# A change to a kernel

A Trainium2 kernel in Tile. Each change is traced through the code before it is run; then its result is given, and at the end why.

## The inputs

From the reference program:

~~~python
D_MODEL = 1024
BATCH = 1
SEQ = 2048
DEPTH = 1
DEC_BATCH = 1
DEC_SEQ = 64
PAST_LEN = 1024
CHUNK = 64
D_MIX = D_MODEL
HEAD_DIM = 64
D_ATTN = D_MIX // 2
D_CMLP = D_MIX - D_ATTN
N_HEADS = D_ATTN // HEAD_DIM
N_KV_HEADS = 2
GQA_GROUP = N_HEADS // N_KV_HEADS
D_KV = N_KV_HEADS * HEAD_DIM
WINDOW = 128
N_PREV_CHUNKS = WINDOW // CHUNK
ROPE_DIM = HEAD_DIM // 4
ROPE_THETA = 500000.0
CMLP_BLOCK = 128
CMLP_GROUP_DIM = 64
CMLP_GROUPS = D_CMLP // CMLP_GROUP_DIM
D_IN = D_ATTN + 2 * D_KV + 2 * D_CMLP
D_FF = ((-(-8 * D_MODEL // 3) + 255) // 256) * 256
ALPHA = (2 * DEPTH) ** 0.25
BETA = (8 * DEPTH) ** -0.25
LN_EPS = 1e-5
NEG_INF = -1e30
kernel_name = "hybrid_swa_sink_chunk_gmlp_stream_step"
_first_inputs = setup_inputs
_narrow_inputs = setup_inputs
~~~

The reference program's inputs, by name, type and shape:

~~~text
x_prompt: float32 [1, 2048, 1024]
x_sample: float32 [1, 64, 1024]
cache_win_k: float32 [1, 1, 128, 2, 64]
cache_win_v: float32 [1, 1, 128, 2, 64]
w_in: float32 [1, 1024, 1792]
ln_v_g: float32 [1, 512]
ln_v_b: float32 [1, 512]
attn_sinks: float32 [1, 8]
w_spatial: float32 [1, 8, 128, 128]
b_spatial: float32 [1, 8, 128]
norm_attn_g: float32 [1, 512]
norm_cmlp_g: float32 [1, 512]
w_out: float32 [1, 1024, 1024]
ln1_g: float32 [1, 1024]
ln1_b: float32 [1, 1024]
w_gate_up: float32 [1, 1024, 5632]
w_down: float32 [1, 2816, 1024]
ln2_g: float32 [1, 1024]
ln2_b: float32 [1, 1024]
~~~

## The kernel

This version passes the check below. Parts that the changes do not touch are left out, as marked.

~~~python
from contextlib import ExitStack
import concourse.bass as bass
import concourse.tile as tile
from concourse import mybir
from concourse._compat import with_exitstack
from concourse.masks import make_identity
F32 = mybir.dt.float32
F32R = mybir.dt.float32r
AF = mybir.ActivationFunctionType
ALU = mybir.AluOpType
AX = mybir.AxisListType
PSUM = bass.MemoryType.PSUM
DRAM = bass.MemoryType.DRAM
P = 128
D = 1024
KD = D // P
NP = 16
NT = 17
SEQ = 2048
DEC = 64
TOK = SEQ + DEC
DFF = 2816
NFF = DFF // P
ALPHA = 2.0 ** 0.25
EPS = 1e-5
GRP = {"A": (0, 512), "B": (512, 256), "C": (768, 512), "D": (1280, 512)}
NB = 4
TB = (512, 512, 512, 576)
NHX = TB[-1] // 2
TILES = tuple(tuple(range(4 * b, 4 * b + (5 if b == NB - 1 else 4))) for b in range(NB))
def rows(t):
    return P if t < NP else DEC
@with_exitstack
def hybrid_step(ctx: ExitStack, tc: tile.TileContext, x_prompt, x_sample, xT_prompt, xT_sample, cache_kT, cache_v, w_in,
                ln_v_g, ln_v_b, sinks, w_spatialT, vecs, w_out, w_gate_up, w_down, ln2_g, ln2_b, rope,
                y_prompt, y_sample, wk_p, wv_p, nk_s, nv_s, nvm_s):
    nc = tc.nc
    ctx.enter_context(tc.manual_schedule())
    x_prompt, x_sample = x_prompt[0], x_sample[0]
    cache_v = cache_v[0, 0]
    w_in, w_out, w_down = w_in[0], w_out[0], w_down[0]
    y_prompt, y_sample = y_prompt[0], y_sample[0]
    def x_rows(t):
        return x_prompt[t * P:(t + 1) * P] if t < NP else x_sample
    const = ctx.enter_context(tc.tile_pool(name="const", bufs=1))
    dram = ctx.enter_context(tc.tile_pool(name="dram", bufs=1, space=DRAM))
    const.tile([P, 24], F32, name="pad")
    edge = ctx.enter_context(tc.tile_pool(name="edge", bufs=1, side="right"))
    edge.tile([P, 24], F32, name="edge")
    wpool = ExitStack()
    wp = wpool.enter_context(tc.tile_pool(name="wp", bufs=14, side="right"))
    cat_d = [dram.tile([P, KD, P], F32, name=f"cat_d{t}") for t in range(NT)]
    h_d = [dram.tile([P, KD, TB[b]], F32, name=f"h_d{b}") for b in range(NB)]
    hy_d = [dram.tile([P, D], F32, name=f"hy_d{t}") for t in range(NT)]
    ident = const.tile([P, P], F32, name="ident")
    make_identity(nc, ident)
    neg_half = const.tile([P, 1], F32, name="neg_half")
    nc.gpsimd.memset(neg_half, -0.5)
    ps1 = ctx.enter_context(tc.tile_pool(name="ps1", bufs=2, space=PSUM))
    warm = const.tile([P, 1], F32, name="warm")
    rstd_a = const.tile([P, NT], F32, name="rstd_a")
    vecT = const.tile([P, 32], F32, name="vecT")
    def rstd(out, var, m, pool):
        e = pool.tile([P, 1], F32, name="rs_e", tag="rs_e", bufs=4)
        nc.vector.tensor_scalar(e[:m], var, EPS, None, op0=ALU.add)
        nc.gpsimd.tensor_tensor(out=out, in0=e[:m], in1=neg_half[:m], op=ALU.pow)
    m1 = ExitStack()
    mp = m1.enter_context(tc.tile_pool(name="mp", bufs=2))
    def raw_tile(name):
        return mp.tile([P, 512], F32, name=name, tag="raw", bufs=4)
    PE, PP, PS, VR = 2, 2, 1, 3
    vv_t = {}
    x_t, xT, w_hl = {}, {}, {}
    def load_x(t):
        src = xT_prompt[t] if t < NP else xT_sample
        for h in range(2):
            x_t[t, h] = raw_tile("x").rearrange("p (k q) -> p k q", q=P)[:, :, :rows(t)]
            nc.sync.dma_start(out=x_t[t, h], in_=src[:, 4 * h:4 * h + 4])
    def split(hi, lo, src, on=None):
        nc.scalar.copy(hi, src)
        (on or nc.vector).tensor_tensor(out=lo, in0=src, in1=hi.bitcast(F32), op=ALU.subtract)
    w_raw = {}
    def step(g, k0):
        return 1 if g == "D" or (g == "A" and k0 == 0) else 1024 // GRP[g][1]
    def load_w(g):
        c0, n = GRP[g]
        kk = 2048 // n
        for k0 in range(0, KD, kk):
            st = step(g, k0)
            big = wp.tile([P, kk, n], F32, name=f"w{g}{k0}r", tag="W") if g != "D" else None
            for j in range(0, kk, st):
                raw = raw_tile("wraw").rearrange("p (k c) -> p k c", c=n) if g == "D" else big[:, j:j + st]
                nc.sync.dma_start(
                    out=raw, in_=w_in[(k0 + j) * P:(k0 + j + st) * P, c0:c0 + n].rearrange("(k p) c -> p k c", p=P))
                w_raw[g, k0 + j] = raw
            if g == "D":
                split_w(g, k0)
    def split_w(g, k0):
        n = GRP[g][1]
        kk = 2048 // n
        st = step(g, k0)
        hi = wp.tile([P, kk, n], F32R, name=f"w{g}{k0}h", tag="W")
        lo = wp.tile([P, kk, n], F32R, name=f"w{g}{k0}l", tag="W")
        for j in range(0, kk, st):
            split(hi[:, j:j + st], lo[:, j:j + st], w_raw.pop((g, k0 + j)))
            for i in range(st):
                w_hl[g, k0 + j + i] = (hi[:, j + i], lo[:, j + i])
    def xT_half(t, h):
        m = rows(t)
        hi = mp.tile([P, 4, P], F32R, name="xh", tag="xh", bufs=4)
        lo = mp.tile([P, 4, P], F32R, name="xl", tag="xl", bufs=4)
        split(hi[:, :, :m], lo[:, :, :m], x_t.pop((t, h)), nc.gpsimd if t > 1 else None)
        for j in range(4):
            xT[t, 4 * h + j] = (hi[:, j, :m], lo[:, j, :m])
    def mm3(out, parts):
        n = len(parts)
        for i, ((ah, al), (bh, bl)) in enumerate(parts):
            nc.tensor.matmul(out, ah, bh, start=(i == 0), stop=False)
            nc.tensor.matmul(out, ah, bl, start=False, stop=False)
            nc.tensor.matmul(out, al, bh, start=False, stop=(i == n - 1))
    def proj(t, g):
        n = GRP[g][1]
        pj = ps1.tile([P, 512], F32, name="pj", tag="pj")
        mm3(pj[:rows(t), :n], [(xT[t, k], w_hl[g, k]) for k in range(KD)])
        return pj
    qk_t, vd, uu, vm, kb, qT = {}, {}, {}, {}, {}, {}
    begun = {}
    def go(f, *a):
        g = begun.pop((f, a), None) or f(*a)
        if next(g, "end") is None:
            begun[f, a] = g
    def do_A(t):
        m = rows(t)
        pj = proj(t, "A")
        qk = qk_t[t] = (mp.tile([P, 2, 512], F32, name="qk", tag="uu", bufs=2).rearrange("p a b -> p (a b)")[:, :640] if t == 1 else
                        mp.tile([P, 640], F32, name="qk", tag="qk", bufs=1))
        yield
        nc.scalar.copy(qk[:m, 0:512].rearrange("p (j g d) -> p g j d", j=4, g=2),
                       pj[:m].rearrange("p (g j d) -> p g j d", g=2, j=4))
    def split_v(t, src, m):
        v = vd[t] = mp.tile([P, 2, 2, 64], F32R, name="vd", tag="vd", bufs=4)
        split(v[:m, :, 0], v[:m, :, 1], src.rearrange("p (g d) -> p g d", g=2))
    def key_buf(t):
        if t not in kb:
            kb[t] = mp.tile([P, 2, 2, 2 * P], F32R, name="kb", tag="kb", bufs=2)
        return kb[t]
    def do_B(t):
        m = rows(t)
# ... lines 149 to 155 left out
        t1 = mp.tile([P, 10, 16], F32, name="rt1", tag="rt1", bufs=1)
        t2 = mp.tile([P, 10, 16], F32, name="rt2", tag="rt2", bufs=1)
# ... lines 158 to 162 left out
        if t >= NP - 1:
            ko, vo = (wk_p, wv_p) if t < NP else (nk_s, nv_s)
            nc.gpsimd.dma_start(out=ko[0, 0], in_=qk[:m, 512:640].rearrange("p (g d) -> p g d", g=2))
            v = mp.tile([P, 512], F32, name="v", tag="vr", bufs=VR)[:, :P]
            nc.vector.tensor_copy(v[:m], pj[:m, 128:256])
            nc.gpsimd.dma_start(out=vo[0, 0], in_=v[:m].rearrange("p (g d) -> p g d", g=2))
    def qk_T(t):
        m = rows(t)
        qk = qk_t[t]
        pq = ps1.tile([P, 4, P], F32, name="qTp", tag="x", bufs=6)
        for j in range(4):
            nc.tensor.transpose(pq[:, j, :m], qk[:m, j * P:(j + 1) * P], ident[:m, :m])
        pk = ps1.tile([P, P], F32, name="kTp", tag="x", bufs=6)
        nc.tensor.transpose(pk[:, :m], qk[:m, 512:640], ident[:m, :m])
        yield
        q = qT[t] = mp.tile([P, 2, 2, 4, 64], F32R, name="qT", tag="qT", bufs=1)
# ... lines 179 to 190 left out
    def split_k(t, cols, src):
        k = key_buf(t)
        for g in range(2):
            own, other = slice(64 * g, 64 * g + 64), slice(64 - 64 * g, 128 - 64 * g)
            nc.scalar.copy(k[own, g, 0, cols], src[own])
            nc.scalar.copy(k[other, g, 0, cols], src[own])
            for half in (own, other):
                nc.vector.tensor_tensor(out=k[half, g, 1, cols], in0=src[own], in1=k[own, g, 0, cols].bitcast(F32), op=ALU.subtract)
    v_t = {}
    def do_C(t):
        m = rows(t)
        pj = proj(t, "C")
        pr = t // 2
        if pr not in uu:
            uu[pr] = mp.tile([P, 2, 512], F32, name="uu", tag="uu", bufs=2)
            vm[pr] = mp.tile([P, 2, 512], F32, name="vm", tag="vm", bufs=1)
        yield
        nc.scalar.activation(uu[pr][:m, t % 2], pj[:m], AF.Gelu_apprx_tanh)
    def do_D(t):
        m = rows(t)
        pj = proj(t, "D")
        yield
        v = mp.tile([P, 512], F32, name="vr", tag="vr", bufs=VR)
        nc.scalar.activation(v[:m], pj[:m], AF.Gelu_apprx_tanh)
        v_t[t] = v
    def norm_vm(t):
        m, v = rows(t), v_t.pop(t)
        st = mp.tile([P, 6], F32, name="vst", tag="vst", bufs=2)
        nc.vector.bn_stats(st[:m], v[:m])
        mv = mp.tile([P, 2], F32, name="vmv", tag="vmv", bufs=2)
        nc.vector.bn_aggr(mv[:m], st[:m])
        rs = mp.tile([P, 1], F32, name="vrs", tag="vrs", bufs=2)
# ... lines 223 to 229 left out
    def gate(pr, h):
# ... lines 231 to 233 left out
        pg = ps1.tile([P, 4, 2, 64], F32, name="pg", tag="x", bufs=6)
# ... lines 235 to 243 left out
    def gate_norm(pr):
# ... lines 245 to 248 left out
        for i, t in enumerate(ts_):
            sq = mp.tile([P, 512], F32, name="sq", tag="vr", bufs=VR)
            ss = mp.tile([P, 1], F32, name="css", tag="css", bufs=2)
            nc.scalar.activation(sq[:m], co[:m, i], AF.Square, accum_out=ss[:m])
            nc.vector.tensor_scalar(ss[:m], ss[:m], 1.0 / 512, None, op0=ALU.mult)
            rs = mp.tile([P, 1], F32, name="crs", tag="crs", bufs=2)
            rstd(rs[:m], ss[:m], m, mp)
            nc.vector.tensor_scalar(co[:m, i], co[:m, i], rs[:m], None, op0=ALU.mult)
    def gate_T(t):
        m, i = rows(t), t % 2
        co = co_t[t // 2]
        pc = ps1.tile([P, 4, P], F32, name="pc", tag="x", bufs=6)
        for j in range(4):
            nc.tensor.transpose(pc[:, j, :m], co[:m, i, j * P:(j + 1) * P], ident[:m, :m])
        yield
        cc = mp.tile([P, 4, P], F32, name="cc", tag="cat", bufs=3)
        nc.vector.tensor_copy(cc[:, :, :m], pc[:, :, :m])
        nc.sync.dma_start(out=cat_d[t][:, 4:8, :m], in_=cc[:, :, :m])
    co_t = {}
    soft, pe_t, pT_t, o_t, ca_t, sqr_t = {}, {}, {}, {}, {}, {}
    def spans(t):
        lo = 0 if t > 0 else P
        return (lo, 192), ((192 if t > 0 else 256, 384) if t < NP else None)
    def attn_S(t, g):
        kq = key_buf(t)
# ... lines 274 to 277 left out
        for p in range(2):
            s_ = ss[p] = ps1.tile([P, 384], F32, name="S", tag="x", bufs=6)
            for e, (c0, c1) in enumerate(both):
                q = qT[t][:, g, e, 2 * p:2 * p + 2].rearrange("p j q -> p (j q)")
                for part in range(2):
                    nc.tensor.matmul(s_[:, c0:c1], q, kq[:, g, part, c0 - P * e:c1 - P * e], start=(part == 0), stop=(part == 1))
        yield
        mx = mp.tile([P, 4], F32, name="mx", tag="mx", bufs=2)
        for p in range(2):
            s_ = ss[p]
            if t > 0 and odd:
                nc.vector.tensor_reduce(out=mx[:, 2 * p:2 * p + 2], in_=s_.rearrange("p (e c) -> p e c", e=2), op=ALU.max, axis=AX.X)
            else:
                for e, sp in enumerate(both):
                    nc.vector.tensor_reduce(out=mx[:, 2 * p + e:2 * p + e + 1], in_=s_[:, sp[0]:sp[1]], op=ALU.max, axis=AX.X)
        nm = mp.tile([P, 4], F32, name="nm", tag="nm", bufs=2)
        dd = mp.tile([P, 4], F32, name="dd", tag="dd", bufs=2)
# ... lines 295 to 297 left out
        es = mp.tile([P, 4], F32, name="es", tag="es", bufs=2)
        den = mp.tile([P, 4], F32, name="den", tag="den", bufs=2)
        pe = mp.tile([P, 2, 384], F32, name="pe", tag="pe", bufs=PE)
        nc.scalar.activation(es[:, sl], dd[:, sl], AF.Exp)
        for p in range(2):
            for e, sp in enumerate(both):
                i = 2 * p + e
                nc.scalar.activation(pe[:, p, sp[0]:sp[1]], ss[p][:, sp[0]:sp[1]], AF.Exp, scale=0.125,
                                     bias=nm[:, i:i + 1], accum_out=den[:, i:i + 1])
        soft[t, g] = es, den, pe
    def attn_N(t, g):
        es, den, pe = soft.pop((t, g))
        (e0, e1), odd = spans(t)
        both = ((e0, e1), odd) if odd else ((e0, e1),)
        sl = slice(0, 4) if odd else slice(0, 4, 2)
        nc.vector.tensor_tensor(out=den[:, sl], in0=den[:, sl], in1=es[:, sl], op=ALU.add)
        nc.vector.reciprocal(out=den[:, sl], in_=den[:, sl])
        for p in range(2):
            for e, sp in enumerate(both):
                i = 2 * p + e
                nc.vector.tensor_scalar(pe[:, p, sp[0]:sp[1]], pe[:, p, sp[0]:sp[1]], den[:, i:i + 1], None, op0=ALU.mult)
        pe_t[t, g] = pe
    def attn_T(t, g):
        pe = pe_t.pop((t, g))
        (e0, e1), odd = spans(t)
        mid = (P, 256) if (t > 0 and odd) else (P, 192)
        w = mid[1] - mid[0]
        hi, lo = (mp.tile([P, 2, 2, P], F32R, name=f"pT{s}", tag="pp", bufs=PP) for s in "hl")
        st = mp.tile([P, 2, 2, P], F32R, name="pTs", tag="ps", bufs=PS)
        whole = ps1.tile([P, 2, 2, P], F32, name="pTp", tag="x", bufs=6)
        halves = ps1.tile([P, 2, P], F32, name="pTp", tag="x", bufs=6)
# ... lines 329 to 344 left out
    def dup_v(t):
        vv = vv_t[t] = mp.tile([P, 2, 2, P], F32R, name="vv", tag="vv", bufs=1)
        for e, v in enumerate((vd[t], vd[t - 1]) if 0 < t < NP else (vd[t],)):
            for half in (slice(0, 64), slice(64, P)):
                nc.gpsimd.tensor_copy(vv[half, e].rearrange("p g d -> p (g d)"),
                                      v[64 * e:64 * e + 64].rearrange("p g s d -> p (g s d)"))
    def attn_PV(t, g):
        hi, lo, st = pT_t.pop((t, g))
        prev = vd[t - 1 if t < NP else "c"] if t > 0 else None
        o_t[t, g] = []
        for e in range(2 if spans(t)[1] else 1):
            o = ps1.tile([P, 2, 2, 64], F32, name=f"o{e}", tag="x", bufs=6)
            o_t[t, g].append(o)
            mm = []
            if e or t > 0:
                v = (vd[t] if e else prev)[:, g].rearrange("p s d -> p (s d)")
                mm = [(v, hi[:, e]), (v, lo[:, e])]
            if not e or t > 0:
                mm.append((vv_t[t][:, e, g], st[:, e]))
            for i, (v, x) in enumerate(mm):
                nc.tensor.matmul(o.rearrange("p a b q -> p (a b q)"), v, x, start=(i == 0), stop=(i == len(mm) - 1))
    def attn_O(t, g):
        os_ = o_t.pop((t, g))
        if g == 0:
            ca_t[t] = mp.tile([P, 4, P], F32, name="ca", tag="cat", bufs=3)
        ca = ca_t[t]
        sq = mp.tile([P, 512], F32, name="osq", tag="vr", bufs=VR)
        for e, o in enumerate(os_):
            rest = sq[0:64, 256 * e:256 * e + 256].rearrange("p (a b q) -> p a b q", a=2, b=2)
            nc.scalar.copy(rest, o[64:P])
# ... lines 375 to 378 left out
        if g == 0:
            return
        m = rows(t)
        sq = sq.rearrange("p (c q) -> p c q", c=4)[:, :, :m]
        nc.scalar.activation(sq, ca[:, :, :m], AF.Square)
        sr = sqr_t[t] = mp.tile([P, P], F32, name="sr", tag="sr", bufs=1)
        nc.vector.tensor_reduce(out=sr[:, :m], in_=sq.rearrange("p c q -> p q c"), op=ALU.add, axis=AX.X)
    def attn_end(t):
        m = rows(t)
        ca = ca_t.pop(t)
        nc.sync.dma_start(out=cat_d[t][:, 0:4, :m], in_=ca[:, :, :m])
        yield
        pr = ps1.tile([P, 2], F32, name="prm", tag="x", bufs=6)
        nc.tensor.matmul(pr[:m], sqr_t.pop(t)[:, :m], rms_w, start=True, stop=True)
        yield
        ms = mp.tile([P, 1], F32, name="ams", tag="ams", bufs=2)
        nc.vector.tensor_copy(ms[:m], pr[:m, 0:1])
        rstd(rstd_a[:m, t:t + 1], ms[:m], m, mp)
# ... lines 397 to 399 left out
    rms_w = mp.tile([P, 2], F32, name="rms_w", tag="rms_w", bufs=1)
# ... lines 401 to 403 left out
    sk = mp.tile([P, 8], F32, name="sk", tag="sk", bufs=1)
    nc.sync.dma_start(out=sk, in_=sinks[0:1, :].to_broadcast([P, 8]))
    rope_sb = mp.tile([P, NT, 32], F32, name="rope_sb", tag="rope", bufs=1)
    nc.sync.dma_start(out=rope_sb, in_=rope)
    split_w("A", 0)
    load_w("B")
    load_w("C")
    xT_half(1, 1)
    lnv_g = mp.tile([P, 512], F32, name="lnv_g", tag="lnv_g", bufs=1)
    nc.sync.dma_start(out=lnv_g, in_=ln_v_g[0:1, :].to_broadcast([P, 512]))
    xT_half(0, 1)
    split_w("A", 4)
    nsink = mp.tile([P, 2, 4], F32, name="nsink", tag="nsink", bufs=1)
    for r in range(2):
        rs_ = slice(64 * r, 64 * r + 64)
        for e in range(2):
            nc.vector.tensor_scalar(nsink[rs_, :, e::2], sk[rs_].rearrange("a (g p r) -> a g p r", g=2, p=2)[:, :, :, r],
                                    -1.0, None, op0=ALU.mult)
    go(do_A, 0)
    go(do_A, 1)
    nc.scalar.copy(warm, neg_half)
    wsT = mp.tile([P, 8, P], F32, name="wsT", tag="wsT", bufs=1)
    nc.sync.dma_start(out=wsT, in_=w_spatialT)
    nc.sync.dma_start(out=vecT, in_=vecs)
    split_w("B", 0)
    go(do_B, 0)
# ... lines 430 to 471 left out
    lnv_b = mp.tile([P, 512], F32, name="lnv_b", tag="lnv_b", bufs=1)
    nc.sync.dma_start(out=lnv_b, in_=ln_v_b[0:1, :].to_broadcast([P, 512]))
    go(attn_T, 0, 1)
    go(attn_O, 0, 0)
# ... lines 476 to 488 left out
    def cache_tile():
        ck = raw_tile("ck")[:, :P]
        nc.sync.dma_start(out=ck, in_=cache_kT)
        split_k(NP, slice(0, P), ck)
        cv = raw_tile("cv")[:, :P]
        nc.sync.dma_start(out=cv.rearrange("p (g d) -> p g d", g=2), in_=cache_v)
        split_v("c", cv, P)
    wo, wo_raw = {}, {}
    def load_wo(hf, n):
        for j in range(4):
            raw = raw_tile("woraw")
            nc.sync.dma_start(out=raw, in_=w_out[(4 * hf + j) * P:(4 * hf + j + 1) * P, n * 512:(n + 1) * 512])
            wo_raw[hf, n, j] = raw
    wo_hl = {}
    def split_wo(hf, n, js):
        if js[0] == 0:
            wo_hl[hf, n] = [wp.tile([P, 4, 512], F32R, name=f"wo{hf}{n}{s}", tag="W") for s in "hl"]
        hi, lo = wo_hl[hf, n]
        for j in js:
            split(hi[:, j], lo[:, j], wo_raw.pop((hf, n, j)), nc.gpsimd if j > 1 else None)
            wo[n, 4 * hf + j] = (hi[:, j], lo[:, j])
    cat_t, xr_t, po_t = {}, {}, {}
    def m2_load(t):
        m = rows(t)
        s = wp.tile([P, 2, D], F32, name="catx", tag="W")
        nc.sync.dma_start(out=s[:, 0].rearrange("p (k q) -> p k q", q=P)[:, :, :m], in_=cat_d[t][:, :, :m])
        nc.sync.dma_start(out=s[:m, 1], in_=x_rows(t))
        cat_t[t] = s
    def m2_split(t, ks=range(KD)):
        m = rows(t)
        s = cat_t[t][:, 0].rearrange("p (k q) -> p k q", q=P)
        if ks[0] == 0:
            xr_t[t] = wp.tile([P, 2, KD, P], F32R, name="cathl", tag="W")
        c = xr_t[t]
        for k in ks:
            gcol = vecT[:, 8 + k:9 + k]
            nc.scalar.activation(c[:, 0, k, :m], s[:, k, :m], AF.Copy, scale=gcol)
            nc.vector.scalar_tensor_tensor(out=c[:, 1, k, :m], in0=s[:, k, :m], scalar=gcol,
                                           in1=c[:, 0, k, :m].bitcast(F32), op0=ALU.mult, op1=ALU.subtract)
    def m2_mm(t, n):
        m = rows(t)
        c = xr_t[t]
        po = po_t[t, n] = [ps1.tile([P, 512], F32, name=f"po{h}", tag="x", bufs=6) for h in range(2)]
        for h in range(2):
            mm3(po[h][:m], [((c[:, 0, k, :m], c[:, 1, k, :m]), wo[n, k]) for k in range(4 * h, 4 * h + 4)])
    def m2_add(t, n):
        m = rows(t)
        ts_ = cat_t[t][:m, 1, n * 512:(n + 1) * 512]
        po = po_t.pop((t, n))
        nc.scalar.activation(ts_, ts_, AF.Copy, scale=ALPHA)
        nc.vector.scalar_tensor_tensor(out=ts_, in0=po[0][:m], scalar=rstd_a[:m, t:t + 1], in1=ts_, op0=ALU.mult, op1=ALU.add)
        nc.vector.tensor_tensor(out=ts_, in0=po[1][:m], in1=ts_, op=ALU.add)
    def m2_ln(t):
        m = rows(t)
        tt = cat_t[t][:, 1]
        st = const.tile([P, 2, 6], F32, name="hst", tag="hst", bufs=2)
        for n in range(2):
            nc.vector.bn_stats(st[:m, n], tt[:m, n * 512:(n + 1) * 512])
        mv = const.tile([P, 2], F32, name="hmv", tag="hmv", bufs=2)
        nc.vector.bn_aggr(mv[:m], st[:m])
        rs = const.tile([P, 1], F32, name="hrs", tag="hrs", bufs=2)
        rstd(rs[:m], mv[:m, 1:2], m, const)
        nc.vector.scalar_tensor_tensor(out=tt[:m], in0=tt[:m], scalar=mv[:m, 0:1], in1=gb_t[0][:m], op0=ALU.subtract, op1=ALU.mult)
        nc.vector.scalar_tensor_tensor(out=tt[:m], in0=tt[:m], scalar=rs[:m], in1=gb_t[1][:m], op0=ALU.mult, op1=ALU.add)
    gb_t = {}
    def m2_gains():
        for v in range(2):
            gb_t[v] = f1.tile([P, KD, P], F32, name="gb", tag="raw", bufs=4).rearrange("p k q -> p (k q)")
            for h in range(2):
                pt = ps1.tile([P, 4, P], F32, name="gbp", tag="pj")
                for j in range(4):
                    c = 16 + 8 * v + 4 * h + j
                    nc.tensor.transpose(pt[:, j], vecT[:, c:c + 1].to_broadcast([P, P]), ident)
                nc.scalar.activation(gb_t[v][:, h * 512:(h + 1) * 512], pt.rearrange("p j q -> p (j q)"), AF.Copy, scale=ALPHA)
    def m2_T(t):
# ... lines 564 to 566 left out
        if t == NT - 1:
            hT = f1.tile([P, KD, DEC], F32, name="hT", tag="hraw", bufs=4)
        for h in range(2):
            pt = ps1.tile([P, 4, P], F32, name="hTp", tag="pj")
# ... lines 571 to 575 left out
        o = (t - 4 * b) * P
        nc.scalar.dma_start(out=h_d[b][:, :, o:o + m], in_=hT[:, :, :m])
        nc.scalar.dma_start(out=hy_d[t][:m], in_=tt[:m])
        del cat_t[t]
    forms = {}
    def prep_steps(b):
        t = {}
        n = TB[b] // 2
        def half_tile(name, bufs):
            return f1.tile([P, 2 * NHX], F32, name=name, tag=name, bufs=bufs)[:, :2 * n].rearrange("p (k t) -> p k t", k=2)
        def load(key, kk, kh, sh):
            t[key, kk] = half_tile("hraw", 4)
            k0 = 4 * kh + 2 * kk
            nc.sync.dma_start(out=t[key, kk], in_=h_d[b][:, k0:k0 + 2, sh * n:(sh + 1) * n])
        def sub(out, x, y, kk):
            if (out, kk) not in t:
                t[out, kk] = half_tile("hsum", 2)
            nc.gpsimd.tensor_tensor(out=t[out, kk], in0=t[x, kk], in1=t[y, kk], op=ALU.subtract)
        def put(prod, key, kk):
            if kk == 0:
                forms[b, prod] = f1.tile([P, 8 * NHX], F32R, name=f"hf{prod}", tag=f"hf{prod}", bufs=1)[:, :8 * n].rearrange(
                    "p (s k t) -> p s k t", s=2, k=4)
            o = forms[b, prod][:, :, 2 * kk:2 * kk + 2]
            split(o[:, 0], o[:, 1], t[key, kk])
        for at_, fn, *args in (
                (-19, load, "b11", 0, 0), (-19, load, "b12", 0, 1), (-15, sub, "t", "b12", "b11"), (-7, put, 1, "b11"),
                (-5, put, 5, "t"), (-5, load, "b22", 1, 1), (-4, sub, "t", "b22", "t"), (-1, put, 6, "t"),
                (-4, sub, "b12", "b22", "b12"), (-2, put, 7, "b12"), (-1, load, "b21", 1, 0), (1, put, 2, "b21"),
                (0, sub, "t", "b21", "t"), (2, put, 4, "t"), (4, put, 3, "b22")):
            for kk in range(2):
                a = args if fn is load else args + [kk]
                if fn is load:
                    a = [args[0], kk] + args[1:]
                yield at_ + kk, lambda fn=fn, a=a: fn(*a)
    gu_raw, gu_src, wf = {}, {}, {}
    early, slabs = True, {}
    def slab(kind, n, make_):
        if not slabs.get(kind):
            t = make_()
            slabs[kind] = [t[:, i] for i in range(n)]
        return slabs[kind].pop(0)
    def slab_form():
        return slab("form", 2, lambda: wp.tile([P, 2, 2, 4, P], F32R, name="wf", tag="W"))
    def slab_piece(key):
        tag = "hraw" if key == 7 else "hsum"
        return f1.tile([P, 4, P], F32, name="wsum", tag=tag, bufs=4 if tag == "hraw" else 2)
    def load_gu(b, i):
        for w in range(2):
            raw = f1.tile([P, KD, P], F32, name="guraw", tag="raw", bufs=4)
            nc.sync.dma_start(out=raw, in_=w_gate_up[w, i])
            gu_raw[b, i, w] = raw
    def sources(b, i):
        g, u = gu_raw.pop((b, i, 0)), gu_raw.pop((b, i, 1))
        gu_src[b, i] = {1: g[:, 0:4], 2: g[:, 4:8], 4: u[:, 4:8], "u0": u[:, 0:4]}
    def sums(b, i, keys=(5, 6, 7)):
        src = gu_src[b, i]
        for key, x, y, op in ((5, "u0", 4, ALU.add), (6, 5, 1, ALU.subtract), (7, 1, "u0", ALU.subtract)):
            if key in keys:
                src[key] = slab_piece(key) if early else f2.tile([P, 4, P], F32, name="wsum", tag="wsum", bufs=3)
                nc.gpsimd.tensor_tensor(out=src[key], in0=src[x], in1=src[y], op=op)
    def form(b, i, prod):
        f = (slab_form if early else lambda: f2.tile([P, 2, 4, P], F32R, name="wf", tag="wf", bufs=7))()
        src = gu_src[b, i][prod]
        split(f[:, 0], f[:, 1], src, nc.gpsimd if prod in (1, 2) and made > EARLY else None)
        wf[b, i, prod] = f
        if prod == 6:
            if not early:
                gu_src[b, i][3] = src
                nc.gpsimd.tensor_tensor(out=src, in0=gu_src[b, i][2], in1=src, op=ALU.subtract)
        elif (b, i, prod) == (0, 0, 4):
            src = gu_src[b, i][3] = f2.tile([P, 4, P], F32, name="wsum", tag="wsum", bufs=3)
            for x, y, op in (("u0", 4, ALU.add), (3, 1, ALU.subtract), (2, 3, ALU.subtract)):
                nc.gpsimd.tensor_tensor(out=src, in0=gu_src[b, i][x], in1=gu_src[b, i][y], op=op)
    ff, acc, part = {}, {}, {}
    def tmp(name):
        if early:
            return slab("tmp", 2, lambda: f1.tile([P, 2, NHX], F32, name=name, tag="hraw", bufs=4))
        return f2.tile([P, NHX], F32, name=name, tag="tmp", bufs=6)
    def product(b, i, prod):
        n = TB[b] // 2
        w, h = wf.pop((b, i, prod)), forms[b, prod]
        bank = {1: "A", 6: "A", 7: "A", 4: "A", 2: "B", 5: "C", 3: "C"}[prod]
        new = prod in (1, 2, 5)
        if new:
            acc[i, bank] = ps1.tile([P, 512], F32, name=f"acc{bank}", tag="x", bufs=6)
        ps = acc[i, bank][:, :n]
        for k in range(4):
            wh, wl, hh, hl = w[:, 0, k], w[:, 1, k], h[:, 0, k, :n], h[:, 1, k, :n]
            nc.tensor.matmul(ps, wh, hh, start=(new and k == 0), stop=False, skip_group_check=not new)
            nc.tensor.matmul(ps, wh, hl, start=False, stop=False, skip_group_check=not new)
            nc.tensor.matmul(ps, wl, hh, start=False, stop=(k == 3), skip_group_check=not new)
        def keep(key):
            part[i, key] = tmp(key)
            nc.scalar.copy(part[i, key][:, :n], ps)
        def add(key, to):
            part[i, key] = a = part.pop((i, to))
            nc.vector.tensor_tensor(out=a[:, :n], in0=ps, in1=a[:, :n], op=ALU.add)
        def out(sh, g, u):
            nc.vector.tensor_tensor(out=g, in0=u, in1=g, op=ALU.mult)
            f = ff[b, i][:, :, sh * n:(sh + 1) * n]
            split(f[:, 0], f[:, 1], g)
        if prod == 1:
            keep("a0")
        elif prod == 6:
            keep("a1")
        elif prod == 7:
            keep("a2")
            part[i, "c22"] = a = part.pop((i, "a2"))
            nc.vector.tensor_tensor(out=a[:, :n], in0=acc[i, "C"][:, :n], in1=a[:, :n], op=ALU.add)
        elif prod == 2:
            add("c11", "a0")
            g = part[i, "c11"][:, :n]
            nc.scalar.activation(g, g, AF.Silu)
        elif prod == 4:
            ff[b, i] = f2.tile([P, 4 * NHX], F32R, name="ff", tag="ff", bufs=4)[:, :4 * n].rearrange("p (s t) -> p s t", s=2)
            out(0, part.pop((i, "c11"))[:, :n], ps)
        elif prod == 3:
            add("c12", "a1")
            g = part.pop((i, "c12"))[:, :n]
            nc.scalar.activation(g, g, AF.Silu)
            out(1, g, part.pop((i, "c22"))[:, :n])
    order = []
    for b in range(NB):
        for i in range(NFF):
            order.append((b, i, 1))
            if i:
                order += [(b, i - 1, 4), (b, i - 1, 3)]
            order += [(b, i, p) for p in (5, 6, 2, 7)]
        order += [(b, NFF - 1, 4), (b, NFF - 1, 3)]
    EARLY = 6
    LOOK = 5
    made = 0
    def make(upto):
        nonlocal made
        while made < min(upto, len(order)):
            b, i, p = order[made]
            if p == 1 and made:
                sources(b, i)
                if made > EARLY:
                    sums(b, i, (5, 6) if i else (5, 6, 7))
            form(b, i, p)
            if made == EARLY:
                sums(0, 1, (5, 6))
            made += 1
            if p == 3:
                if (b, i + 1) in gu_src and 7 not in gu_src[b, i + 1]:
                    sums(b, i + 1, (7,))
                nx = b * NFF + i + 2
                if nx < NB * NFF:
                    load_gu(nx // NFF, nx % NFF)
    for t in range(2, NP):
        a = t - 1
        go(do_A, t)
        go(do_A, t)
        go(norm_vm, a)
        go(attn_S, a, 1)
        go(attn_S, a, 1)
        go(norm_vm, a)
        go(do_B, t)
        if t + 1 < NT:
            xT_half(t + 1, 0)
        go(do_B, t)
        if t % 2 and t > 2:
            go(gate_T, t - 3)
        go(attn_T, a, 0)
        go(attn_end, a - 1)
        if t % 2 and t > 2:
            go(gate_T, t - 2)
        go(attn_S, a, 1)
        if t % 2 and t > 2:
            go(gate_T, t - 3)
        go(do_C, t)
        go(attn_T, a, 0)
        if t % 2 and t > 2:
            go(gate_T, t - 2)
        go(attn_T, a, 0)
        go(do_C, t)
        attn_PV(a, 0)
        if t + 2 < NT:
            load_x(t + 2)
        go(attn_end, a - 1)
        go(do_B, t)
        attn_N(a, 1)
        go(qk_T, t)
        go(attn_end, a - 1)
        go(attn_T, a, 1)
        if t + 1 < NT:
            xT_half(t + 1, 1)
        go(attn_O, a, 0)
        go(do_D, t)
        go(qk_T, t)
        go(qk_T, t)
        go(attn_T, a, 1)
        go(attn_S, t, 0)
        if t % 2 == 0:
# ... lines 771 to 896 left out
    f1 = fl.enter_context(tc.tile_pool(name="f1", bufs=1))
    m2_gains()
    for t in range(NT - 4):
# ... lines 900 to 910 left out
        if t == 6:
            prep = [f for _, f in sorted(prep_steps(0), key=lambda e: e[0])]
        if t >= 6:
            for _ in range(4):
# ... lines 915 to 944 left out
    m2_mm(16, 0)
    make(EARLY - 1)
    m2_T(14)
    m2_add(16, 0)
# ... lines 949 to 958 left out
    product(*order[4])
    make(EARLY)
    product(*order[5])
    assert not prep
    early = False
    wpool.close()
    f2 = fl.enter_context(tc.tile_pool(name="f2", bufs=1, side="right"))
    ln2g = f2.tile([P, D], F32, name="ln2g")
    nc.scalar.dma_start(out=ln2g, in_=ln2_g[0:1, :].to_broadcast([P, D]))
    ln2b = f2.tile([P, D], F32, name="ln2b")
    nc.scalar.dma_start(out=ln2b, in_=ln2_b[0:1, :].to_broadcast([P, D]))
    wd, d_raw = {}, {}
    def load_d(b, i, h):
        raw = f2.tile([P, 512], F32, name="draw", tag="draw", bufs=3)
        nc.sync.dma_start(out=raw, in_=w_down[i * P:(i + 1) * P, h * 512:(h + 1) * 512])
        d_raw[b, i, h] = raw
    def split_d(b, i, h):
        hl = f2.tile([P, 2, 512], F32R, name="wd", tag="wd", bufs=5)
        split(hl[:, 0], hl[:, 1], d_raw.pop((b, i, h)))
        wd[b, i, h] = hl
    def down(b, c, t, h, last=False):
        m, o = rows(t), (t - 4 * b) * P
        units[0] += 1
        on_x = units[0] % 3 == 0
        pd = ps1.tile([P, 512], F32, name="pd", tag="x" if on_x else "pj", bufs=6 if on_x else 2)
        mm3(pd[:m], [((ff[b, i][:, 0, o:o + m], ff[b, i][:, 1, o:o + m]), (wd[b, i, h][:, 0], wd[b, i, h][:, 1]))
                     for i in (2 * c, 2 * c + 1)])
        y = y_t[t][:m, h * 512:(h + 1) * 512]
        nc.vector.tensor_tensor(out=y, in0=pd[:m], in1=y, op=ALU.add)
    y_t, units = {}, [0]
    def new_y(t):
        m = rows(t)
        y_t[t] = f2.tile([P, D], F32, name="y", tag="y", bufs=5)
        nc.sync.dma_start(out=y_t[t][:m], in_=hy_d[t][:m])
    def moments(s_, m):
        s_["mv"] = f2.tile([P, 2], F32, name="ymv", tag="ymv", bufs=3)
        nc.vector.bn_aggr(s_["mv"][:m], s_["st"][:m])
        s_["rs"] = f2.tile([P, 2], F32, name="yrs", tag="yrs", bufs=3)
        rstd(s_["rs"][:m, 0:1], s_["mv"][:m, 1:2], m, f2)
    def stats(s_, z, m, h):
        if h == 0:
            s_["st"] = f2.tile([P, 2, 6], F32, name="yst", tag="yst", bufs=3)
        nc.vector.bn_stats(s_["st"][:m, h], z[h][:m])
    def shift_of(s_, m):
        mv, rs = s_["mv"], s_["rs"]
        nc.vector.scalar_tensor_tensor(out=rs[:m, 1:2], in0=mv[:m, 0:1], scalar=-1.0, in1=rs[:m, 0:1],
                                       op0=ALU.mult, op1=ALU.mult)
    def y_out(t):
        return y_prompt[t * P:(t + 1) * P] if t < NP else y_sample
    def finish_steps(t):
        s_, m = {}, rows(t)
        def z(h):
            return y_t[t][:, h * 512:(h + 1) * 512]
        def norm():
            shift_of(s_, m)
            nc.scalar.activation(y_t[t][:m], y_t[t][:m], AF.Identity, scale=s_["rs"][:m, 0:1], bias=s_["rs"][:m, 1:2])
        def gain():
            for h in range(2):
                nc.vector.tensor_tensor(out=z(h)[:m], in0=z(h)[:m], in1=ln2g[:m, h * 512:(h + 1) * 512], op=ALU.mult)
        def shift():
            for h in range(2):
                nc.gpsimd.tensor_tensor(out=z(h)[:m], in0=z(h)[:m], in1=ln2b[:m, h * 512:(h + 1) * 512], op=ALU.add)
            nc.sync.dma_start(out=y_out(t), in_=y_t.pop(t)[:m])
        return [lambda: stats(s_, (z(0), z(1)), m, 0), lambda: (stats(s_, (z(0), z(1)), m, 1), moments(s_, m)), norm, gain, shift]
    zs, zp, zm = {}, {}, {}
    def z_mm(k, h, i):
        t = TILES[-1][k]
        m, o = rows(t), k * P
        i += NFF - 2
        if i == NFF - 2:
            zp[k, h] = ps1.tile([P, 512], F32, name="zp", tag="x", bufs=6)
            zs[k, h] = y_t[t][:, h * 512:(h + 1) * 512]
        f, w, out = ff[NB - 1, i][:, :, o:o + m], wd[NB - 1, i, h], zp[k, h][:m]
        first, last = i == NFF - 2, i == NFF - 1
        nc.tensor.matmul(out, f[:, 0], w[:, 0], start=first, stop=False)
        nc.tensor.matmul(out, f[:, 0], w[:, 1], start=False, stop=False)
        nc.tensor.matmul(out, f[:, 1], w[:, 0], start=False, stop=last)
    def z_add(k, h):
        m = rows(TILES[-1][k])
        z = zs[k, h]
        nc.vector.tensor_tensor(out=z[:m], in0=zp.pop((k, h))[:m], in1=z[:m], op=ALU.add)
    def z_stats(k, h):
        m = rows(TILES[-1][k])
        stats(zm.setdefault(k, {}), (zs[k, 0], zs.get((k, 1))), m, h)
    def z_moments(k):
        m = rows(TILES[-1][k])
        moments(zm[k], m)
        zm[k]["sub"] = zm[k]["mv"][:m, 0:1], ALU.subtract
    def z_sum(k, h):
        m = rows(TILES[-1][k])
        if h == 0:
            zm[k] = {x: f2.tile([P, 2], F32, name=f"z{x}", tag=f"z{x}", bufs=3) for x in ("sum", "sq", "mv", "rs")}
        nc.scalar.activation(zs[k, h][:m], zs[k, h][:m], AF.Copy, accum_out=zm[k]["sum"][:m, h:h + 1])
    def z_mean(k):
        m = rows(TILES[-1][k])
        sm, mv = zm[k]["sum"], zm[k]["mv"]
        nc.vector.tensor_scalar(mv[:m, 0:1], sm[:m, 0:1], sm[:m, 1:2], -1.0 / D, op0=ALU.add, op1=ALU.mult)
        zm[k]["sub"] = mv[:m, 0:1], ALU.add
    def z_sq(k, h):
        m = rows(TILES[-1][k])
        sq = f2.tile([P, 512], F32, name="zsq", tag="wsum", bufs=3)
        nc.scalar.activation(sq[:m, :512], zs[k, h][:m], AF.Square, bias=zm[k]["mv"][:m, 0:1], accum_out=zm[k]["sq"][:m, h:h + 1])
    def z_var(k):
        m = rows(TILES[-1][k])
        sq, mv = zm[k]["sq"], zm[k]["mv"]
        nc.vector.tensor_scalar(mv[:m, 1:2], sq[:m, 0:1], sq[:m, 1:2], 1.0 / D, op0=ALU.add, op1=ALU.mult)
        rstd(zm[k]["rs"][:m, 0:1], mv[:m, 1:2], m, f2)
    def z_dve(k, h):
        m = rows(TILES[-1][k])
        z, s_, hs = zs[k, h], zm[k], slice(h * 512, (h + 1) * 512)
        mean, op = s_["sub"]
        nc.vector.scalar_tensor_tensor(out=z[:m], in0=z[:m], scalar=mean, in1=ln2g[:m, hs], op0=op, op1=ALU.mult)
        nc.vector.scalar_tensor_tensor(out=z[:m], in0=z[:m], scalar=s_["rs"][:m, 0:1], in1=ln2b[:m, hs], op0=ALU.mult, op1=ALU.add)
        nc.sync.dma_start(out=y_out(TILES[-1][k])[:, hs], in_=z[:m])
    def z_norm(k, h):
        m = rows(TILES[-1][k])
        z, s_ = zs[k, h], zm[k]
        mean, op = s_["sub"]
        nc.vector.scalar_tensor_tensor(out=s_["rs"][:m, 1:2], in0=mean, scalar=-1.0 if op == ALU.subtract else 1.0, in1=s_["rs"][:m, 0:1],
                                       op0=ALU.mult, op1=ALU.mult)
        nc.scalar.activation(z[:m], z[:m], AF.Identity, scale=s_["rs"][:m, 0:1], bias=s_["rs"][:m, 1:2])
    def z_pool(k, h):
        m = rows(TILES[-1][k])
        z, hs = zs[k, h], slice(h * 512, (h + 1) * 512)
        nc.gpsimd.tensor_tensor(out=z[:m], in0=z[:m], in1=ln2g[:m, hs], op=ALU.mult)
        nc.gpsimd.tensor_tensor(out=z[:m], in0=z[:m], in1=ln2b[:m, hs], op=ALU.add)
        nc.sync.dma_start(out=y_out(TILES[-1][k])[:, hs], in_=z[:m])
    make(EARLY + LOOK)
    todo = {}
    def at(pos, f):
        todo.setdefault(pos, []).append(f)
    start = {}
    for pos, o in enumerate(order):
        start[o] = pos
    NO = len(order) // NB
    for t in TILES[0]:
        at(6 + t, lambda t=t: new_y(t))
    for b in range(NB):
        first, last = b * NO, b == NB - 1
        for c in range(NFF // 2):
            p0 = start[b, 2 * c + 1, 3]
            d_load, d_split = (-8, -1, -5, -3), (-3, 5, -1, 4)
            if last and c == NFF // 2 - 1:
                d_load, d_split = (-12, -8, -12, -11), (-5, -1, -6, -4)
            for h in range(2):
                for i in (2 * c, 2 * c + 1):
                    at(p0 + d_load[2 * (i % 2) + h], lambda b=b, i=i, h=h: load_d(b, i, h))
                    at(p0 + d_split[2 * (i % 2) + h], lambda b=b, i=i, h=h: split_d(b, i, h))
            if c < NFF // 2 - 1:
                where = (2, 3, 4, 5, 7, 8, 9, 10, 12, 13) if last else (2, 4, 5, 7, 9, 10, 12, 13)
                for k, (h, t) in enumerate((h, t) for h in range(2) for t in TILES[b]):
                    at(p0 + where[k], lambda b=b, c=c, t=t, h=h: down(b, c, t, h))
            elif not last:
                new = list(TILES[b + 1])
                at(p0 + 3, lambda t=new.pop(0): new_y(t))
                for k, t in enumerate(TILES[b]):
                    for h in range(2):
                        at(p0 + (6, 7, 8, 9, 10, 11, 12, 13)[2 * k + h], lambda b=b, c=c, t=t, h=h: down(b, c, t, h))
                    steps = finish_steps(t)
                    for q, f in zip((7, 8, 9, 10, 11), steps):
                        at(p0 + 2 * k + q, f)
                    at(p0 + 2 * k + 13, lambda t=new.pop(0): new_y(t)) if new else None
        if not last:
            for pos, f in prep_steps(b + 1):
                at(first + NO - 1 + pos, f)
    for pos in range(EARLY, len(order)):
        b, i, p = order[pos]
        make(pos + 1 + LOOK)
        product(b, i, p)
        for f in todo.pop(pos, []):
            f()
    assert not todo
    z_mm(0, 1, 0)
    z_mm(0, 0, 0)
    z_mm(0, 0, 1)
    z_mm(0, 1, 1)
    z_mm(1, 1, 0)
    z_mm(1, 0, 0)
    z_mm(1, 0, 1)
    z_mm(1, 1, 1)
    z_mm(2, 0, 0)
    z_mm(2, 0, 1)
    z_mm(2, 1, 0)
    z_mm(2, 1, 1)
    z_add(0, 0)
    z_add(0, 1)
    z_sum(0, 0)
    z_sum(0, 1)
    z_mean(0)
    z_sq(0, 1)
    z_add(1, 0)
    z_sq(0, 0)
    z_var(0)
    z_mm(3, 0, 0)
    z_mm(3, 0, 1)
    z_add(1, 1)
    z_stats(1, 0)
    z_stats(1, 1)
    z_mm(4, 0, 0)
    z_norm(0, 1)
    z_mm(3, 1, 0)
    z_moments(1)
    z_mm(3, 1, 1)
    z_mm(4, 1, 0)
    z_pool(0, 1)
    z_add(2, 0)
    z_mm(4, 0, 1)
    z_mm(4, 1, 1)
    z_sum(2, 0)
    z_add(2, 1)
    z_dve(0, 0)
# ... lines 1170 to 1196 left out
_OUTS = [((1, 2048, 1024), 'float32'), ((1, 64, 1024), 'float32'), ((1, 1, 128, 2, 64), 'float32'),
         ((1, 1, 128, 2, 64), 'float32'), ((1, 1, 64, 2, 64), 'float32'), ((1, 1, 64, 2, 64), 'float32'),
         ((1, 1, 64, 8, 64), 'float32')]
def _rope_table():
    import numpy as np
    f = np.float32
    inv = np.power(f(500000.0), -np.arange(8, dtype=f) * f(2.0 / 16), dtype=f)
    pos = np.zeros((17, 128), f)
    pos[:16] = np.arange(2048, dtype=f).reshape(16, 128)
    pos[16, :64] = 1024 + np.arange(64, dtype=f)
    ang = pos[:, :, None] * inv
    c, s = np.cos(ang), np.sin(ang)
    return np.ascontiguousarray(np.concatenate([c, c, -s, s], -1).transpose(1, 0, 2).astype(f))
def _layout(inputs):
    import numpy as np
    a = {k: np.asarray(v) for k, v in inputs.items()}
    def features(x):
        return x.reshape(-1, KD, P).transpose(2, 1, 0)
    xp = a["x_prompt"][0].reshape(NP, P, KD, P).transpose(0, 3, 2, 1)
    cols = np.concatenate([a[n].reshape(-1, P) for n in ("b_spatial", "norm_attn_g", "norm_cmlp_g", "ln1_g", "ln1_b")]).T
    gu = a["w_gate_up"].reshape(KD, P, 2, NFF, P).transpose(2, 3, 1, 0, 4)
    named = [("x_prompt", a["x_prompt"]), ("x_sample", a["x_sample"]), ("xT_prompt", xp),
             ("xT_sample", features(a["x_sample"])), ("cache_kT", a["cache_win_k"].reshape(P, P).T),
             ("cache_v", a["cache_win_v"]), ("w_in", a["w_in"]), ("ln_v_g", a["ln_v_g"]), ("ln_v_b", a["ln_v_b"]),
             ("sinks", a["attn_sinks"]), ("w_spatialT", a["w_spatial"][0].transpose(2, 0, 1)), ("vecs", cols),
             ("w_out", a["w_out"]), ("w_gate_up", gu), ("w_down", a["w_down"]), ("ln2_g", a["ln2_g"]),
             ("ln2_b", a["ln2_b"]), ("rope", _rope_table())]
    return [(n, np.ascontiguousarray(v)) for n, v in named]
def kernel(**inputs):
    import numpy as _np
# ... lines 1227 to 1232 left out
    for name, a in _layout(inputs):
        arrays[f"in_{name}_dram"] = a
        args.append(nc.dram_tensor(f"in_{name}_dram", a.shape, _mybir.dt.from_np(a.dtype), kind="ExternalInput").ap())
    for i, (shape, dtype) in enumerate(_OUTS):
        dt = _mybir.dt.from_np(_np.dtype(dtype))
        args.append(nc.dram_tensor(f"out_{i}_dram", shape, dt, kind="ExternalOutput").ap())
    with _tile.TileContext(nc) as tc:
        hybrid_step(tc, *args)
    r = _run(nc, [arrays], core_ids=[0])
    return tuple(r.results[0][f"out_{i}_dram"] for i in range(len(_OUTS)))
~~~

## The check

Each version is built for the chip and then run in the instruction-level simulator with its race detector on. The run must end, and the outputs must be finite and agree with the reference within bounds. A version can fail by a data race, a semaphore race, a deadlock, NaN or inf, wrong values, a read of memory that it has not written, or a refusal by the build. The simulator fills memory that was never written with NaN and refuses most reads of bytes that still belong to an earlier tile. Tile gives a tile its slot at its first write; tiles of one tag take their slots in the order in which the code first writes them, while other ready work may be reordered; a deadlock over slots is found when the kernel is built.

## Change 1, to the kernel above

~~~diff
--- before.py
+++ after.py
@@ -52,6 +52,7 @@
     cat_d = [dram.tile([P, KD, P], F32, name=f"cat_d{t}") for t in range(NT)]
     h_d = [dram.tile([P, KD, TB[b]], F32, name=f"h_d{b}") for b in range(NB)]
     hy_d = [dram.tile([P, D], F32, name=f"hy_d{t}") for t in range(NT)]
+    wf_d = [[dram.tile([P, 2, 4, P], F32, name=f"wf_d{i}_{p}") for p in (3, 5, 6, 7)] for i in range(NFF)]
     ident = const.tile([P, P], F32, name="ident")
     make_identity(nc, ident)
     neg_half = const.tile([P, 1], F32, name="neg_half")
@@ -622,7 +623,8 @@
     def load_gu(b, i):
         for w in range(2):
             raw = f1.tile([P, KD, P], F32, name="guraw", tag="raw", bufs=4)
-            nc.sync.dma_start(out=raw, in_=w_gate_up[w, i])
+            k0 = 4 if b and w else 0
+            nc.sync.dma_start(out=raw[:, k0:], in_=w_gate_up[w, i][:, k0:])
             gu_raw[b, i, w] = raw
     def sources(b, i):
         g, u = gu_raw.pop((b, i, 0)), gu_raw.pop((b, i, 1))
@@ -634,10 +636,16 @@
                 src[key] = slab_piece(key) if early else f2.tile([P, 4, P], F32, name="wsum", tag="wsum", bufs=3)
                 nc.gpsimd.tensor_tensor(out=src[key], in0=src[x], in1=src[y], op=op)
     def form(b, i, prod):
-        f = (slab_form if early else lambda: f2.tile([P, 2, 4, P], F32R, name="wf", tag="wf", bufs=7))()
+        f = wf[b, i, prod] = (slab_form if early else lambda: f2.tile([P, 2, 4, P], F32R, name="wf", tag="wf", bufs=7))()
+        if prod in (3, 5, 6, 7):
+            kept = wf_d[i][(3, 5, 6, 7).index(prod)]
+            if b:
+                nc.sync.dma_start(out=f.bitcast(F32), in_=kept)
+                return
         src = gu_src[b, i][prod]
         split(f[:, 0], f[:, 1], src, nc.gpsimd if prod in (1, 2) and made > EARLY else None)
-        wf[b, i, prod] = f
+        if prod in (3, 5, 6, 7):
+            nc.sync.dma_start(out=kept, in_=f.bitcast(F32))
         if prod == 6:
             if not early:
                 gu_src[b, i][3] = src
@@ -711,14 +719,14 @@
             b, i, p = order[made]
             if p == 1 and made:
                 sources(b, i)
-                if made > EARLY:
+                if made > EARLY and b == 0:
                     sums(b, i, (5, 6) if i else (5, 6, 7))
             form(b, i, p)
             if made == EARLY:
                 sums(0, 1, (5, 6))
             made += 1
             if p == 3:
-                if (b, i + 1) in gu_src and 7 not in gu_src[b, i + 1]:
+                if b == 0 and (b, i + 1) in gu_src and 7 not in gu_src[b, i + 1]:
                     sums(b, i + 1, (7,))
                 nx = b * NFF + i + 2
                 if nx < NB * NFF:
@@ -1098,26 +1106,32 @@
         for c in range(NFF // 2):
             p0 = start[b, 2 * c + 1, 3]
             d_load, d_split = (-8, -1, -5, -3), (-3, 5, -1, 4)
+            if c in (0, NFF // 2 - 1) or last and c == NFF // 2 - 2:
+                d_load, d_split = (-8, -3, -5, -3), (-3, 1, -1, 1)
             if last and c == NFF // 2 - 1:
-                d_load, d_split = (-12, -8, -12, -11), (-5, -1, -6, -4)
+                d_load, d_split = (-12, -4, -12, -11), (-5, -1, -6, -4)
             for h in range(2):
                 for i in (2 * c, 2 * c + 1):
                     at(p0 + d_load[2 * (i % 2) + h], lambda b=b, i=i, h=h: load_d(b, i, h))
                     at(p0 + d_split[2 * (i % 2) + h], lambda b=b, i=i, h=h: split_d(b, i, h))
             if c < NFF // 2 - 1:
                 where = (2, 3, 4, 5, 7, 8, 9, 10, 12, 13) if last else (2, 4, 5, 7, 9, 10, 12, 13)
-                for k, (h, t) in enumerate((h, t) for h in range(2) for t in TILES[b]):
+                units_ = [(h, t) for h in range(2) for t in TILES[b]]
+                if c == 0 and b:
+                    units_.sort(key=lambda e: e[1])
+                    where = (3, 4, 6, 7, 9, 10, 12, 13, 14, 15)
+                for k, (h, t) in enumerate(units_):
                     at(p0 + where[k], lambda b=b, c=c, t=t, h=h: down(b, c, t, h))
             elif not last:
                 new = list(TILES[b + 1])
                 at(p0 + 3, lambda t=new.pop(0): new_y(t))
                 for k, t in enumerate(TILES[b]):
                     for h in range(2):
-                        at(p0 + (6, 7, 8, 9, 10, 11, 12, 13)[2 * k + h], lambda b=b, c=c, t=t, h=h: down(b, c, t, h))
+                        at(p0 + 4 + 2 * k + h, lambda b=b, c=c, t=t, h=h: down(b, c, t, h))
                     steps = finish_steps(t)
-                    for q, f in zip((7, 8, 9, 10, 11), steps):
+                    for q, f in zip((6, 7, 10, 11, 12), steps):
                         at(p0 + 2 * k + q, f)
-                    at(p0 + 2 * k + 13, lambda t=new.pop(0): new_y(t)) if new else None
+                    at(p0 + 2 * k + 14, lambda t=new.pop(0): new_y(t)) if new else None
         if not last:
             for pos, f in prep_steps(b + 1):
                 at(first + NO - 1 + pos, f)
~~~

### Trace

1. Hunks in order.
 - `wf_d`: 22 × 4 DRAM tiles [P, 2, 4, P] F32, each uniquely named.
 - `load_gu`: for b > 0 and w = 1 only `raw[:, 4:]` is loaded (tag "raw", 4 slots).
 - `form`: products 3, 5, 6, 7 are stored to `wf_d` in block 0 and loaded by DMA into the "wf" tile (7 slots) in later blocks. `wf[...]` is assigned first.
 - `make`: `sums` only for b == 0.
 - Schedule: `d_load`/`d_split` for c = 0, c = 10 and last c = 9; last c = 10 has one load moved from -8 to -4. c = 0 of b > 0 is sorted by t with a new `where`. c = 10 downs, finish steps and `new_y` move. Tags: draw 3, wd 5, y 5, ff 4, "x" 6, "pj" 2.

2. DRAM tiles. Each is 128·2·4·128·4 = 512 KiB, 88 of them 44 MiB, small against HBM. Names differ by i and p, in the manner of `cat_d`. Index `(3, 5, 6, 7).index(prod)` is the same for store and load. Does every load have a store? Block 0 forms 3, 5, 6, 7 for every i, including early ones (positions 1, 2, 4) through `slab_form`. Stores precede loads by about 154 positions, and a DRAM tile is tracked like `h_d`, so each load waits on its store's completion.

3. Unwritten half of u. For b > 0, `"u0": u[:, 0:4]` is never written. Who reads it? `sums` keys 5 and 7, and the `(0, 0, 4)` branch. Both `sums` calls in `make` now need b == 0; `sums(0, 1, (5, 6))` is block 0. Forms 1, 2, 4 read g halves and `u[:, 4:8]`, all loaded. Nothing reads u0.

4. `gu_src[b, i][3]` and key 6 are missing for b > 0; the `return` after the load precedes `src = gu_src[b, i][prod]`, so no KeyError. In block 0, product 6 still stores f before `src` is overwritten, and f is a separate tile.

5. Operand types. `f.bitcast(F32)` on both sides makes the DMA F32 to F32; the Trainium skill ties a casting DMA to GpSimd, and here no cast exists on `nc.sync`. The bytes are those that `split` produced as F32R, so the matmul sees the same values. Could the builder demand an F32R-typed producer for an F32R matmul operand? The Trainium skill does not say, and nothing printed closes it; it stays a residual risk.

6. "wf" slots. At pos, `make(pos + 6)` forms index pos + 5; seven back is pos - 2, whose product is emitted. The store is one more reader, emitted in `form` itself. No forward wait.

7. Positions. Per block NO = 5 + 21·7 + 2 = 154. start[i, 3] = 7 + 7i up to i = 20, then 153. So p0 = 14 + 14c for c ≤ 9, and 153 for c = 10. First load is 14 - 8 = 6 = EARLY, which is reached. Last block c = 9: 602 + 13 = 615, the last position.

8. draw (3 slots), new tuple: loads e0 -8, o0 -5, e1 and o1 -3; splits e0 -3, o0 -1, e1 and o1 +1. At -3 the list runs split e0 before the two loads (h = 0 appended first), so o1 takes e0's slot after its reader. Last c = 9 splits at 137, 139, 141, 141; c = 10 loads at 141, 141, 142, 149, splits 147 (o0), 148 (e0), 149 (o1), 152 (e1). Load e1 at 149 needs o0's split at 147. All backward.

9. wd (5 slots).
 - Ordinary c = 9 to c = 10: e0 150, o0 152 (needs c9 e0, last used 147), e1 154, o1 154 (c9 o1, last 153). Next c = 0, p0 = 168: 165, 167 (c10 e0, last 163), 169, 169 (c10 e1, last 164). Fine.
 - b = 1, 2, c = 0 to c = 1: o0' at p0 + 13 needs c0 e0, whose last down is h0, t3 at +12. Fine.
 - b = 3, five tiles: h0 units fall at 3, 6, 9, 12, 14. o0' split at +13 needs c0 e0, read by the down at +14. That is a wait on code emitted later.

10. Is that a cycle? Blocked: ScalarE and VectorE at relative 27, after product 27 and the down of that position. PE must reach the down at 28. Product 28 is (3, 3): not `new`, its wf was formed five earlier, and acc C's reader (product 7 at 25) was emitted before. The down is unit 264 + 9 = 273, divisible by 3, so it uses tag "x". The x order is A3 (19), d (20), C3 (22), B3 (24), d (24), A4 (26), this one. Six back is A3, whose last reader is the VectorE multiply in `out(0, ...)` of product 27, emitted before the split. So PE proceeds, frees e0, and the split resumes. The version before the change has the same shape: last c = 10 e1 split at 152 needs c9 o1, read by the down at 153.
 Then o1' at 32 needs o0 (28) and e1' at 33 needs e1 (29): fine.

11. "x" elsewhere. c = 10 downs at 157..164. b = 0 on x at 157, 160, 163: six back from C1 (162) is A0, last read 160; from d (163) it is C0, last read 161. b = 1 on x at 159, 162: from d (162) it is A0. b = 2 on x at 158, 161, 164: from C1 it is A0, from B1 C0. c = 0 of b = 1 (18, 23, 27): from d 23 it is A2, last read 20. b = 2 (17, 21, 26): from C3 (22) it is A2. All backward.

12. Readiness of wd: c = 10 uses h1 at p0 + 5, c = 0 at +4; splits at +1. For c = 0, b = 0 h1 starts at 9. ff: ff[b+1, 2] at relative 174 takes ff20's slot, last read 164. ff4 at 34 takes ff0's, last read 29.

13. y (5 slots). First new at +3 is the fifth slot. k-th finish stores at 12 + 2k; its replacement arrives at 14 + 2k. Next block's downs, counted from the old p0, start at +18 (t0), 21, 24, 27, 29, against `new_y` at 3, 14, 16, 18, 20. Finish stats at 6 + 2k follow downs at 4 + 2k and 5 + 2k. yrs, 3 slots: k = 3 takes k = 0's at 13, last read at 10. Sorting by t is what keeps t1 after its load.

14. Lines left out (m2_T, early prep, the tail) keep their text; the verdict does not rest on them.

15. Weighing: every moved read has its writer earlier, and the one forward slot wait has no cycle. The riskiest accesses are the DMA-filled F32R tiles, closed for values by the stored `split` result, and the wd slot at relative 27, closed by A3's reader preceding the split. The forecast is a pass, with some doubt over a builder rule on F32R producers.

Verdict before the run: it passes the check (chance of passing: 75 in 100).

### Result

The version passed the check. It also gave the right result on a Trainium2 chip.

## Why change 1 passed

A near version deadlocked:

~~~text
DeadlockException: Deadlock detected!
Tile draw_23174 (needed by I-23175, InstDMACopy from kernel.py::981) is waiting for a slot of tag 'draw' (without tag= or offset=, a tile's tag is its name) of pool 'f2' (bufs=3); all of that tag's slots are held by draw_23108, draw_23146, draw_23148.
If the tiles on a line above must be live at the same time, raise bufs= for their tag or give some of them another tag.
  line 1253, in kernel: with _tile.TileContext(nc) as tc:
~~~

From that version to this one:

~~~diff
--- before.py
+++ after.py
@@ -1107,5 +1107,5 @@
             p0 = start[b, 2 * c + 1, 3]
             d_load, d_split = (-8, -1, -5, -3), (-3, 5, -1, 4)
-            if c in (0, NFF // 2 - 1):
+            if c in (0, NFF // 2 - 1) or last and c == NFF // 2 - 2:
                 d_load, d_split = (-8, -3, -5, -3), (-3, 1, -1, 1)
             if last and c == NFF // 2 - 1:
~~~

The tightest place is tag "draw", 3 slots, between c = 9 and c = 10 of the last block. With p0 = 140, `(-8, -3, -5, -3), (-3, 1, -1, 1)` loads c = 9 at 132, 135, 137, 137 and splits it at 137, 139, 141, 141. The c = 10 loads stand at 141, 141, 142, 149, and the 141 splits are appended before the 141 loads. Each load therefore finds its slot's reader already written: c = 10's first three take slots read at 139, 141, 141, its fourth the one read at 147.

Without `or last and c == NFF // 2 - 2`, c = 9 keeps `(-8, -1, -5, -3), (-3, 5, -1, 4)`: its last two splits fall at 144 and 145, behind loads at 141 and 142 that need their slots. The message says just this: a load waits for a slot of tag "draw", all three held. Likely draw_23108 is c = 9's load at 139, draw_23146 and draw_23148 the adjacent pair at 141, draw_23174 the load at 142; the message does not name them. The slot rule comes from the message and the task. Why the builder could not reach the later split is not shown: the "wd" split at relative 27 also precedes its reader at 28, and that passed.

The trace in hindsight. Step 8 decided it: it lists the last block's c = 9 splits at 137, 139, 141, 141 against c = 10 loads at 141, 141, 142, 149 and finds every slot freed earlier, which is exactly what the near version lacks.

Recounted, these two sentences are false. Step 15 speaks of "the one forward slot wait", but there is a second one on "wd": in the last block the c = 10 split of e1 at 152 takes the slot of c = 9's e1, read by the down at 153 (step 10 gives this shape only for the version before). Step 13 ends with "Sorting by t is what keeps t1 after its load", but unsorted the first down of t1 would stand at +19 with the new `where`, still behind its `new_y` at +14.

The result settles step 5's doubt for this case: here the F32R tile filled by the DMA from the DRAM tile `wf_d` through `f.bitcast(F32)` is accepted by the builder, and the chip's result was right. It also settles step 10: the forward waits on "wd", the one traced there and the one at 152, do not deadlock. Step 14's left-out lines did no harm.

To carry over. When loads of a small tag are moved in a position schedule, list each group's loads and reading splits by position across the group boundary, and check that the split freeing each slot is written before the load that takes it, including the order within one position.
